# A change to a kernel

A Trainium2 kernel in Tile. Each change is traced through the code before it is run; then its result is given, and at the end why.

## The inputs

From the reference program:

~~~python
D_MODEL = 1024
BATCH = 1
SEQ = 512
DEPTH = 1
LRU_WIDTH = 1024
LRU_HEADS = 16
LRU_HEAD_DIM = LRU_WIDTH // LRU_HEADS
LRU_CONV = 4
LRU_C = 8.0
HYENA_WIDTH = 1024
HYENA_ORDER = 2
HYENA_CONV = 3
FILTER_EMB = 33
FILTER_BANDS = (FILTER_EMB - 1) // 2
FILTER_HIDDEN = 64
DECAY_FAST = 0.3
DECAY_SLOW = 1.5
DECAY_TARGET = 1e-2
N_BRANCHES = 2
IN_COLS = 2 * LRU_WIDTH + (HYENA_ORDER + 1) * HYENA_WIDTH + N_BRANCHES * D_MODEL
N_EXPERTS = 16
CAPACITY_FACTOR = 2
D_FF_EXPERT = 2 * D_MODEL
EPS = 1e-6
kernel_name = "hybrid_rglru_hyena_ecmoe_encoder"
~~~

The reference program's inputs, by name, type and shape:

~~~text
x: float32 [1, 512, 1024]
g_mix: float32 [1, 1024]
w_in: float32 [1, 1024, 7168]
conv_a_w: float32 [1, 4, 1024]
conv_a_b: float32 [1, 1024]
lru_w_r: float32 [1, 2, 16, 64, 64]
lru_b_r: float32 [1, 2, 1024]
lru_w_i: float32 [1, 2, 16, 64, 64]
lru_b_i: float32 [1, 2, 1024]
lru_lambda: float32 [1, 2, 1024]
w_a_out: float32 [1, 1024, 1024]
conv_b_w: float32 [1, 3, 3072]
conv_b_b: float32 [1, 3072]
filt_w1: float32 [1, 33, 64]
filt_b1: float32 [1, 64]
filt_w2: float32 [1, 64, 64]
filt_b2: float32 [1, 64]
filt_w3: float32 [1, 64, 4096]
filt_freq: float32 [1, 2, 64]
filt_bias: float32 [1, 2, 1024]
w_b_out: float32 [1, 1024, 1024]
w_o: float32 [1, 1024, 1024]
g_ffn: float32 [1, 1024]
w_router: float32 [1, 1024, 16]
w_gate: float32 [1, 16, 1024, 2048]
w_up: float32 [1, 16, 1024, 2048]
w_down: float32 [1, 16, 2048, 1024]
g_final: float32 [1024]
~~~

## The kernel

This version passes the check below. Parts that the changes do not touch are left out, as marked.

~~~python
import heapq
import math
from contextlib import ExitStack
import numpy as np
import concourse.bass as bass
import concourse.tile as tile
from concourse import mybir
from concourse._compat import with_exitstack
F32 = mybir.dt.float32
F32R = mybir.dt.float32r
I32 = mybir.dt.int32
AF = mybir.ActivationFunctionType
# ... lines 13 to 16 left out
S = 512
D = 1024
NE = 16
# ... lines 20 to 22 left out
KT = D // 128
CV = {}
_o = 0
for _n, _w in (("g_mix", 8), ("ca_w", 32), ("ca_b", 8), ("b_r", 16), ("b_i", 16), ("lam", 16),
               ("cb_w", 72), ("cb_b", 24), ("fbias", 16), ("g_ffn", 8)):
    CV[_n] = (_o, _w)
    _o += _w
# ... lines 30 to 56 stand in the diff
        self.t = 0
        self.n = 0
        self.q = []
    def at(self, lag, fn):
        heapq.heappush(self.q, (self.t + lag, self.n, fn))
        self.n += 1
    def tick(self):
        self.t += 1
        self.run()
    def run(self):
        while self.q and self.q[0][0] <= self.t:
            heapq.heappop(self.q)[2]()
    def flush(self):
        while self.q:
            self.tick()
def win(ap, dims, off=0):
    return bass.AP(tensor=ap.tensor, offset=ap.offset + off, ap=[list(ap.ap[0])] + [list(d) for d in dims])
@with_exitstack
def block_kernel(ctx, tc, A, out, dbg=None):
    nc = tc.nc
    V, P, T, G, SY = nc.vector, nc.scalar, nc.tensor, nc.gpsimd, nc.sync
# ... lines 78 to 80 left out
    def open_(*names):
        for nm in names:
            side, tags = POOLS[nm]
            opened[nm] = tc.alloc_tile_pool(name=nm, bufs=1, side=side, reuse_waits="tile")
            for t, n in tags.items():
                where[t] = (opened[nm], n)
    def close_(*names):
        for nm in names:
            opened.pop(nm).release()
    dram = ctx.enter_context(tc.tile_pool(name="dr", bufs=1, space=DRAM))
    cnt = [0]
    def t_(shape, dt=F32, nm="t"):
        cnt[0] += 1
        pool, n = where[nm]
        return pool.tile(shape, dt, name=f"{nm}{cnt[0]}", tag=nm, bufs=n)
    def act(out, in_, func=AF.Copy, **kw):
        P.activation(out=out, in_=in_, func=func, **kw)
    def tt(e, out, a, b, op):
        e.tensor_tensor(out=out, in0=a, in1=b, op=op)
    def stt(out, a, s, b, op0, op1):
        V.scalar_tensor_tensor(out=out, in0=a, scalar=s, in1=b, op0=op0, op1=op1)
    def f(ap):
        return ap.bitcast(F32)
    def dump(nm, ap):
        if nm in dbg:
            SY.dma_start(out=dbg[nm], in_=ap)
    df = Defer()
    psx = ExitStack()
    psp = psx.enter_context(tc.tile_pool(name="ps", bufs=8, space=PSUM))
# ... lines 110 to 116 stand in the diff
    ident = t_([128, 128], nm="ident")
    P.dma_start(out=ident, in_=A["ident"])
    cv = t_([128, NCV], nm="cv")
    P.dma_start(out=cv, in_=A["cvec"])
    fpar = t_([128, 4], nm="fpar")
    P.dma_start(out=fpar, in_=A["fpar"])
    zT = t_([33, S], nm="zT")
    P.dma_start(out=zT, in_=A["zT"])
    w1 = t_([33, 64], nm="w1")
    P.dma_start(out=w1, in_=A["fw1"])
    w2 = t_([64, 128], nm="w2")
    P.dma_start(out=w2, in_=A["fw2"])
# ... lines 129 to 131 left out
    def cvr(nm):
        o, w = CV[nm]
        return cv[:, o:o + w]
    wlist = []
    for i in range(8):
        wlist.append(("w_in", 2048 + i * 128))
    for i in range(8):
        wlist.append(("w_in", 3072 + i * 128))
    for i in range(8):
        wlist.append(("w_in", 4096 + i * 128))
# ... lines 142 to 153 stand in the diff
        i = wst["raw"]
        if i >= len(wlist):
            return
        wst["raw"] += 1
        src, c0 = wlist[i]
        r = t_([128, KT, 128], nm="wr")
        SY.dma_start(out=r, in_=A[src][:, c0:c0 + 128].rearrange("(k p) c -> p k c", p=128))
        wraw[i] = r
# ... lines 162 to 172 left out
    def proj(hi, lo):
        h, l = wsp.pop(wst["use"])
        wst["use"] += 1
        p = ps_()
        n = 0
        for a, b in ((h, hi), (l, hi), (h, lo)):
            for k in range(KT):
                T.matmul(p, lhsT=a[:, k, :], rhs=b[k], start=(n == 0), stop=(n == 23))
                n += 1
        return p
    def slot():
        w_raw()
        w_prep()
# ... lines 186 to 217 stand in the diff
        u = t_([128, n], nm="ru")
        V.tensor_scalar(m, ssq, 1.0 / D, EPS, op0=ALU.mult, op1=ALU.add)
        act(r, m, AF.Sqrt)
        V.reciprocal(out=r, in_=r)
        tt(V, u, r, r, ALU.mult)
# ... lines 223 to 233 left out
    hT2 = t_([128, 2, KT, S], F32R, nm="hT2")
    hTh = [hT2[:, 0, k, :] for k in range(KT)]
    hTl = [hT2[:, 1, k, :] for k in range(KT)]
    for k in range(KT):
        p = ps_()
        for i in range(4):
# ... lines 240 to 367 stand in the diff
        stt(o[:, 1:S], p[:, 0:S - 1], cvs("cb_w", ch), o[:, 1:S], ALU.mult, ALU.add)
        stt(o[:, 0:S - 1], p[:, 1:S], cvs("cb_w", 48 + ch), o[:, 0:S - 1], ALU.mult, ALU.add)
        return o
    eoT = {}
    def fold(z):
        eo = t_([128, 2, 256], nm="eo")
# ... lines 374 to 376 left out
    def eo_trans(n, i, eo):
        key = (n, i // 2)
        if i % 2 == 0:
            eoT[key] = (t_([128, 4, 256], F32R, nm="eoh"), t_([128, 4, 256], F32R, nm="eol"))
        hi, lo = eoT[key]
        p = ps_()
        for q in range(4):
            T.transpose(p[:, q * 128:(q + 1) * 128], eo[:, q // 2, (q % 2) * 128:(q % 2 + 1) * 128], ident)
        pv = p.rearrange("p (q c) -> p q c", q=4)
        c0 = (i % 2) * 128
        act(hi[:, :, c0:c0 + 128], pv)
        tt(V, lo[:, :, c0:c0 + 128], pv, f(hi)[:, :, c0:c0 + 128], ALU.subtract)
    def job_prep(n, j):
        k_load(n, j)
        for i in (2 * j, 2 * j + 1):
            eo = fold(zt[n, i])
            df.at(2, lambda i=i, eo=eo: eo_trans(n, i, eo))
    Ks, Y = {}, {}
    def k_load(n, j):
        kv = kd[n, j].rearrange("p (a b) -> p a b", a=4)
        ks = []
        for fc in range(4):
            k = t_([128, 768], nm="K")
            P.dma_start(out=k, in_=kv[:, fc, :])
            ks.append(k)
        Ks[n, j] = ks
    def fwd(n, j):
        hi, lo = eoT.pop((n, j))
        k = Ks.pop((n, j))
        ys = []
        for fc in range(4):
            p = ps_()
            for q in range(2):
                tab = (FC, FS)[q]
# ... lines 411 to 416 left out
            def post(p=p, fc=fc):
                pr = t_([128, 2, 512], nm="pr")
                tt(V, pr, win(p, [[0, 2], [1, 512]]), win(k[fc], [[256, 2], [1, 512]]), ALU.mult)
                y = t_([128, 2, 256], nm="y")
                tt(G, y, pr[:, :, 0:256], pr[:, :, 256:512], ALU.add)
                yh = t_([128, 512], F32R, nm="yh")
                yl = t_([128, 512], F32R, nm="yl")
                yv = y.rearrange("p a b -> p (a b)")
                act(yh, yv)
                tt(V, yl, yv, f(yh), ALU.subtract)
                ys.append((yh, yl))
            post()
        Y[n, j] = ys
    def inv(n, i):
        ys = Y[n, i // 2]
        p = ps_()
        for q in range(2):
            tab = (IC, IS)[q]
            m = 0
            for a, b in ((0, 0), (1, 0), (0, 1)):
                for fc in range(4):
                    c0 = (1 - q) * 256 + (i % 2) * 128
# ... lines 439 to 443 left out
    def inv_post(n, i, p):
        qs = t_([128, 256], nm="qs")
# ... lines 446 to 448 left out
        tt(V, y[:, 255::-1], p[:, 0:256], qs, ALU.subtract)
        stt(y, zt.pop((n, i)), cvs("fbias", n * 8 + i), y, ALU.mult, ALU.add)
        z = t_([128, S], nm="z")
        tt(G, z, y, gt.pop((n, i)), ALU.mult)
        if n == 0:
            zt[1, i] = z
# ... lines 455 to 486 stand in the diff
        df.at(1, lambda: inv_post(n, i, p))
# ... lines 488 to 559 stand in the diff
            P.dma_start(out=bd[h * 64:h * 64 + 64, :, h * 64:h * 64 + 64],
                        in_=A["lru_wg"][i, h].rearrange("p (g c) -> p g c", g=4))
        slot()
        p = proj(hTh, hTl)
        def post():
            xa = t_([128, S], nm="xa")
            act(xa, p, AF.Identity, scale=cvs("ca_w", 16 + i), bias=cvs("ca_b", i))
            stt(xa[:, 2:S], p[:, 0:S - 2], cvs("ca_w", i), xa[:, 2:S], ALU.mult, ALU.add)
            stt(xa[:, 1:S], p[:, 0:S - 1], cvs("ca_w", 8 + i), xa[:, 1:S], ALU.mult, ALU.add)
# ... lines 569 to 575 stand in the diff
        def post():
            u = t_([128, S], nm="gu")
            act(u, p, AF.Square)
            c1 = math.sqrt(2.0 / math.pi)
            V.tensor_scalar(u, u, c1 * 0.044715, c1, op0=ALU.mult, op1=ALU.add)
            tt(V, u, u, p, ALU.mult)
# ... lines 582 to 595 stand in the diff
        slot()
        p = proj(hTh, hTl)
        def post():
            t = t_([128, S], nm="tg")
# ... lines 600 to 626 stand in the diff
            r = t_([128, KT, 128], nm="wr")
            c0 = q * 256 + j * 128
            SY.dma_start(out=r, in_=A["w_o"][:, c0:c0 + 128].rearrange("(k p) c -> p k c", p=128))
# ... lines 630 to 660 stand in the diff
    P.dma_start(out=slotc, in_=A["slotc"])
    rt = t_([16, 2048], nm="rt")
    sel = rt[:, 0:1024].rearrange("e (p c) -> e p c", p=8)
    P.dma_start(out=sel, in_=A["sel"].rearrange("e (p c) -> e p c", p=8))
    gff = t_([128, D], nm="gff")
    P.dma_start(out=gff, in_=A["g_ffn_b"])
    wr = t_([128, KT, NE], nm="wrt")
    P.dma_start(out=wr, in_=A["w_router"].rearrange("(k p) e -> p k e", p=128))
    wq = []
    for pr in range(8):
# ... lines 671 to 674 left out
    wtile = {}
    wn = [0]
    def e_load(q=SY):
        i = wn[0]
        if i >= len(wq):
# ... lines 680 to 686 stand in the diff
        else:
# ... lines 688 to 707 stand in the diff
            for a, b in ((mh, 0), (mh, 1), (ml, 0)):
                for k in range(KT):
# ... lines 710 to 753 stand in the diff
        T.transpose(p[0:16, i * 128:(i + 1) * 128], aff[:, i, :], ident)
    V.tensor_copy(affT, p[0:16])
    work = t_([16, S], nm="work")
    m8 = t_([16, 8], nm="m8")
    src = affT
    for r in range(8):
        V.max(out=m8, in_=src)
        V.match_replace(out=work, in_to_replace=m8, in_values=src, imm_value=-1.0)
        src = work
    msk = t_([16, S], nm="msk")
    posm = rt[:, 1536:2048]
# ... lines 765 to 771 stand in the diff
    p = ps_()
    for i in range(4):
        T.transpose(p[:, i * 16:(i + 1) * 16], posm[:, i * 128:(i + 1) * 128], ident[0:16, 0:16])
# ... lines 775 to 782 stand in the diff
        cnt[0] += 1
        return ps2.tile(list(shape), F32, name=f"q{cnt[0]}", tag=tag, bufs=bufs)
    def gather(pr):
        pm = t_([128, 4, 128], nm="pm")
# ... lines 787 to 791 left out
        for b in range(2):
            p = p2("m", 2)
            for k in range(4):
                kk = 4 * b + k
# ... lines 796 to 803 left out
        T.matmul(pa, lhsT=sel[:, pr, :], rhs=affT, start=True, stop=True)
        T.matmul(pb, lhsT=sel[:, pr, :], rhs=posm, start=True, stop=True)
# ... lines 806 to 827 left out
    def down_part(pr, c, s, acc):
# ... lines 829 to 832 left out
        st = t_([128, 4, 128], nm="sT")
        act(st.rearrange("p j c -> p (j c)"), p)
        wa, wb = wtile.pop(("w_down", ea, c)), wtile.pop(("w_down", eb, c))
# ... lines 836 to 843 left out
    def scatter(pr, ye, sc, done=None):
# ... lines 845 to 860 left out
    for pr in range(8):
# ... lines 862 to 877 left out
    SY.dma_start(out=gfin, in_=A["g_fin_b"])
    down_part(*prev)
    ye = ye_of(prev[3])
    sf = t_([128, 4], nm="sf")
    def done(i):
        o = hh[:, i, :]
        act(o, xm[:, i, :], AF.Square, accum_out=sf[:, i:i + 1])
        r = rstd_of(sf[:, i:i + 1], 1)
# ... lines 886 to 892 stand in the diff
    L = S
    tl = np.linspace(0.0, 1.0, L, dtype=f32)
    w = (f32(2.0 * math.pi / L) * np.arange(L, dtype=f32)).astype(f32)[:, None]
    fb = np.linspace(1e-4, 15, 16, dtype=f32)[None, :]
    a = (w * fb).astype(f32)
    z = np.concatenate([tl[:, None], np.cos(a), -np.sin(a)], axis=-1).astype(f32)
    dl = np.abs(np.linspace(math.log(1e-2) / 1.5, math.log(1e-2) / 0.3, 1024, dtype=f32))
    decay = np.exp(-(tl[:, None] * dl[None, :]).astype(f32)).astype(f32)
    fr = np.arange(256)
# ... lines 902 to 913 left out
    return {
        "ident": np.eye(128, dtype=f32),
        "zT": np.ascontiguousarray(z[t].T),
        "decay": np.ascontiguousarray(decay[t]),
# ... lines 918 to 925 stand in the diff
    g = {k: np.asarray(v) for k, v in inp.items()}
    def ch(v):
        return v.reshape(-1, 128).T
    cvec = np.concatenate([ch(g["g_mix"]), ch(g["conv_a_w"]), ch(g["conv_a_b"]), ch(g["lru_b_r"]), ch(g["lru_b_i"]),
# ... lines 930 to 957 left out
~~~

## The check

Each version is built for the chip and then run in the instruction-level simulator with its race detector on. The run must end, and the outputs must be finite and agree with the reference within bounds. A version can fail by a data race, a semaphore race, a deadlock, NaN or inf, wrong values, a read of memory that it has not written, or a refusal by the build. The simulator fills memory that was never written with NaN and refuses most reads of bytes that still belong to an earlier tile. Tile gives a tile its slot at its first write; tiles of one tag take their slots in the order in which the code first writes them, while other ready work may be reordered; a deadlock over slots is found when the kernel is built.

## Change 1, to the kernel above

~~~diff
--- before.py
+++ after.py
@@ -30,27 +30,28 @@
 NCV = _o
 POOLS = {
     "base": ("left", dict(ident=1, cv=1, fpar=1, l8=1, l16=1, hb=1, quarter=1, sp=4, spi=1, ssq=1, rm=2, rr=2, ru=2,
-                          iota=1, slotc=1, ssq2=1, aff=1, mx=1, sm=1, m8=1, pT=1, sf=1)),
-    "A": ("left", dict(hT2=1, wr=4, wh=2, wl=2)),
-    "zz": ("left", dict(z=10)),
+                          iota=1, slotc=1, ssq2=1, aff=1, mx=1, sm=1, m8=1, pT=1, sf=1, wrt=1, dmy=1, gw=1)),
+    "A": ("right", dict(hT2=1, wr=4, wh=2, wl=2)),
+    "bx": ("left", dict(bd=2, xa=2)),
+    "zz": ("left", dict(z=9, gx=4)),
     "S": ("left", dict(Sh=1, Sl=1, S0=1)),
     "F0": ("right", dict(x=4, junk=1, zT=1, w1=1, w2=1, sa=1, sk=1, s=2)),
-    "F": ("left", dict(KCh=1, KCl=1, KSh=1, KSl=1, tr=1, wf=1, wb=1, wc=2, wst=2, EDh=8, EDl=8, ed=3, bs=2, Kt=3, dec=4)),
-    "H": ("left", dict(FCh=1, FCl=1, FSh=1, FSl=1, ICh=1, ICl=1, ISh=1, ISl=1, tr=1, K=5, yh=5, yl=5, eoh=2, eol=2,
-                       pr=2, y=2, qs=2, yt=2, eo=3, gx=4)),
-    "mA": ("left", dict(mA=8, tg=4)),
+    "F": ("left", dict(dec=4, wf=1, wb=1, wc=2, wst=4, ed=3, KCh=1, KCl=1, KSh=1, KSl=1, pr=1, EDh=6, EDl=6, bs=2,
+                       kr=3, ki=2)),
+    "H": ("left", dict(FCh=1, FCl=1, FSh=1, FSl=1, ICh=1, ICl=1, ISh=1, ISl=1, K=5, yh=5, yl=5, eoh=2, eol=2,
+                       pr=2, y=2, qs=2, yt=2, eo=2)),
+    "mA": ("left", dict(mA=8, tg=7)),
     "hA": ("left", dict(hAh=8, hAl=8)),
-    "L": ("left", dict(bd=2, la=4, le=4, li=4, lh=4, xa=2, gu=3)),
-    "pers": ("right", dict(xm=1, rt=1, gff=1, wrt=1)),
+    "L": ("left", dict(la=4, le=4, li=4, lh=4, gu=3)),
     "m": ("right", dict(mh=8, ml=8)),
-    "wo0": ("right", dict(woh0=1, wol0=1)),
     "z2": ("left", dict(z2h=8, z2l=8, zr=2)),
-    "wo1": ("right", dict(wr=4, woh1=1, wol1=1, xr=1, jk=1)),
-    "we0": ("left", dict(we0=5)),
+    "pers": ("left", dict(xm=1, rt=1, gff=1)),
+    "xo": ("right", dict(xr=7)),
+    "we0": ("left", dict(we0=4)),
     "T": ("right", dict(hh=1, xe=2, pm=1, sc=2, sg=2, sT=2, ye=1)),
-    "rout": ("right", dict(hT=1, work=1, msk=1)),
+    "rout": ("right", dict(work=1, msk=1)),
     "we1": ("left", dict(we1=2)),
-    "we2": ("left", dict(we2=1)),
+    "we2": ("left", dict(we2=2)),
 }
 class Defer:
     def __init__(self):
@@ -110,7 +111,12 @@
     def ps_():
         cnt[0] += 1
         return psp.tile([128, 512], F32, name=f"ps{cnt[0]}", tag="ps")
-    open_("base", "A", "zz", "S", "F0")
+    open_("base", "A", "bx", "zz", "S", "F0")
+    dmy = t_([128, 1], nm="dmy")
+    V.memset(dmy, 1.0)
+    def preload(func):
+        act(dmy, dmy, func)
+    preload(AF.Sqrt)
     xt = [t_([128, D], nm="x") for _ in range(4)]
     for i in range(4):
         SY.dma_start(out=xt[i], in_=A["x"][i * 128:(i + 1) * 128, :])
@@ -142,12 +148,13 @@
     for i in range(8):
         wlist.append(("w_in", i * 128))
         wlist.append(("w_in", 1024 + i * 128))
-    for i in range(8):
-        wlist.append(("w_in", 5120 + i * 128))
-        wlist.append(("w_a_out", i * 128))
-    for i in range(8):
-        wlist.append(("w_in", 6144 + i * 128))
-        wlist.append(("w_b_out", i * 128))
+    for g0, wo_ in ((5120, "w_a_out"), (6144, "w_b_out")):
+        for i in range(6):
+            wlist.append(("w_in", g0 + i * 128))
+        for i in range(8):
+            wlist.append((wo_, i * 128))
+            if i < 2:
+                wlist.append(("w_in", g0 + (6 + i) * 128))
     wraw, wsp = {}, {}
     wst = {"raw": 0, "prep": 0, "use": 0}
     def w_raw():
@@ -186,32 +193,6 @@
         df.tick()
     for _ in range(4):
         w_raw()
-    def sin_of(p, b, fr, np_):
-        a = t_([np_, S], nm="sa")
-        k = t_([np_, S], nm="sk")
-        V.tensor_scalar(a, p, b, fr, op0=ALU.add, op1=ALU.mult)
-        V.tensor_scalar(k, a, float(1 / (2 * math.pi)), 12582912.0, op0=ALU.mult, op1=ALU.add)
-        V.tensor_scalar(k, k, -12582912.0, None, op0=ALU.add)
-        stt(a, k, -6.28125, a, ALU.mult, ALU.add)
-        stt(a, k, -(2 * math.pi - 6.28125), a, ALU.mult, ALU.add)
-        V.tensor_scalar(a, a, 3.1415925, -3.1415925, op0=ALU.min, op1=ALU.max)
-        s = t_([np_, S], nm="s")
-        act(s, a, AF.Sin)
-        return s
-    p = ps_()
-    T.matmul(p[0:64], lhsT=w1, rhs=zT, start=True, stop=True)
-    s1 = sin_of(p[0:64], fpar[0:64, 0:1], fpar[0:64, 2:3], 64)
-    p = ps_()
-    T.matmul(p, lhsT=w2, rhs=s1, start=True, stop=True)
-    s2 = sin_of(p, fpar[:, 1:2], fpar[:, 3:4], 128)
-    Sh = t_([128, S], F32R, nm="Sh")
-    Sl = t_([64, S], F32R, nm="Sl")
-    act(Sh, s2)
-    tt(V, Sl, s2[0:64], f(Sh)[0:64], ALU.subtract)
-    S0 = t_([64, 128], nm="S0")
-    V.memset(S0, 0.0)
-    V.tensor_scalar(S0[:, 0:1], s2[0:64, 0:1], -1.0, None, op0=ALU.mult)
-    dump("S", s2)
     def rstd_of(ssq, n):
         m = t_([128, n], nm="rm")
         r = t_([128, n], nm="rr")
@@ -240,128 +221,116 @@
             T.transpose(p[:, i * 128:(i + 1) * 128], xt[i][:, k * 128:(k + 1) * 128], ident)
         act(hTh[k], p, AF.Copy, scale=cvs("g_mix", k))
         stt(hTl[k], p, cvs("g_mix", k), f(hTh[k]), ALU.mult, ALU.subtract)
-    close_("F0")
-    open_("F")
-    def table(nm, shape, e):
-        r = t_(shape, nm="tr")
-        P.dma_start(out=r, in_=A[nm].rearrange("p (a b) -> p a b", a=shape[1]))
+    def table(nm, shape):
+        r = t_([128, 2, 512], nm="pr").rearrange("p a b -> p (a b)")
+        P.dma_start(out=r, in_=A[nm])
+        r = r.rearrange("p (a b) -> p a b", a=shape[1])
         h = t_(shape, F32R, nm=nm + "h")
         l = t_(shape, F32R, nm=nm + "l")
         act(h, r)
-        tt(e, l, r, f(h), ALU.subtract)
+        tt(G, l, r, f(h), ALU.subtract)
         return h, l
-    KC = table("KC", [128, 4, 256], V)
-    KS = table("KS", [128, 4, 256], V)
-    dec = [t_([128, D], nm="dec") for _ in range(4)]
-    for i in range(4):
-        SY.dma_start(out=dec[i], in_=A["decay"][i * 128:(i + 1) * 128, :])
-    lam = cvr("lam")
-    l8 = t_([128, 16], nm="l8")
-    l16 = t_([128, 16], nm="l16")
-    n_ = t_([128, 16], nm="sp")
-    k_ = t_([128, 16], nm="sp")
-    e_ = t_([128, 16], nm="sp")
-    q_ = t_([128, 16], nm="sp")
-    ki = t_([128, 16], I32, nm="spi")
-    V.tensor_scalar(n_, lam, -1.0, None, op0=ALU.mult)
-    tt(V, n_, n_, lam, ALU.max)
-    V.tensor_scalar(n_, n_, 86.0, None, op0=ALU.min)
-    V.tensor_scalar(k_, n_, 1.0 / math.log(2.0), 12582912.0, op0=ALU.mult, op1=ALU.add)
-    V.tensor_scalar(k_, k_, -12582912.0, None, op0=ALU.add)
-    stt(n_, k_, -0.693145751953125, n_, ALU.mult, ALU.add)
-    stt(n_, k_, -(math.log(2.0) - 0.693145751953125), n_, ALU.mult, ALU.add)
-    V.tensor_scalar(n_, n_, -1.0, None, op0=ALU.mult)
-    V.memset(e_, 1.0 / 40320.0)
-    for c in (5040.0, 720.0, 120.0, 24.0, 6.0, 2.0, 1.0, 1.0):
-        tt(V, e_, e_, n_, ALU.mult)
-        V.tensor_scalar(e_, e_, 1.0 / c, None, op0=ALU.add)
-    V.tensor_scalar(k_, k_, -8388608.0, 1065353216.0, op0=ALU.mult, op1=ALU.add)
-    V.tensor_copy(ki, k_)
-    tt(V, e_, e_, ki.bitcast(F32), ALU.mult)
-    V.tensor_scalar(q_, e_, 2.0, None, op0=ALU.add)
-    V.reciprocal(out=q_, in_=q_)
-    tt(V, e_, e_, q_, ALU.mult)
-    tt(V, q_, e_, e_, ALU.mult)
-    V.memset(k_, 2.0 / 19.0)
-    for c in (17.0, 15.0, 13.0, 11.0, 9.0, 7.0, 5.0, 3.0, 1.0):
-        tt(V, k_, k_, q_, ALU.mult)
-        V.tensor_scalar(k_, k_, 2.0 / c, None, op0=ALU.add)
-    tt(V, k_, k_, e_, ALU.mult)
-    V.tensor_scalar(n_, lam, -1.0, 0.0, op0=ALU.mult, op1=ALU.max)
-    tt(V, k_, k_, n_, ALU.add)
-    V.tensor_scalar(l8, k_, -4.0, None, op0=ALU.mult)
-    V.tensor_scalar(l16, k_, -8.0, None, op0=ALU.mult)
-    hb = t_([128, 32], nm="hb")
-    V.tensor_scalar(hb[:, 0:16], cvr("b_r"), 0.5, None, op0=ALU.mult)
-    V.tensor_scalar(hb[:, 16:32], cvr("b_i"), 0.5, None, op0=ALU.mult)
-    quarter = t_([128, 1], nm="quarter")
-    V.memset(quarter, 0.25)
+    def sin_of(p, b, fr, np_):
+        a = t_([np_, S], nm="sa")
+        k = t_([np_, S], nm="sk")
+        V.tensor_scalar(a, p, b, fr, op0=ALU.add, op1=ALU.mult)
+        V.tensor_scalar(k, a, float(1 / (2 * math.pi)), 12582912.0, op0=ALU.mult, op1=ALU.add)
+        V.tensor_scalar(k, k, -12582912.0, None, op0=ALU.add)
+        stt(a, k, -6.28125, a, ALU.mult, ALU.add)
+        stt(a, k, -(2 * math.pi - 6.28125), a, ALU.mult, ALU.add)
+        V.tensor_scalar(a, a, 3.1415925, -3.1415925, op0=ALU.min, op1=ALU.max)
+        s = t_([np_, S], nm="s")
+        act(s, a, AF.Sin)
+        return s
+    Sh = t_([128, S], F32R, nm="Sh")
+    Sl = t_([64, S], F32R, nm="Sl")
+    S0 = t_([64, 128], nm="S0")
+    s1 = []
+    def feat1():
+        p = ps_()
+        T.matmul(p[0:64], lhsT=w1, rhs=zT, start=True, stop=True)
+        s1.append(sin_of(p[0:64], fpar[0:64, 0:1], fpar[0:64, 2:3], 64))
+    def feat2():
+        p = ps_()
+        T.matmul(p, lhsT=w2, rhs=s1[0], start=True, stop=True)
+        s2 = sin_of(p, fpar[:, 1:2], fpar[:, 3:4], 128)
+        act(Sh, s2)
+        tt(V, Sl, s2[0:64], f(Sh)[0:64], ALU.subtract)
+        V.memset(S0, 0.0)
+        V.tensor_scalar(S0[:, 0:1], s2[0:64, 0:1], -1.0, None, op0=ALU.mult)
+        dump("S", s2)
     kd = dram.tile([2, 4, 128, 12 * 256], F32, name="kd")
-    def filt_a(n, hf):
+    def filt_load(n, hf):
         wf = t_([128, 512], nm="wf")
         wb = t_([128, 512], nm="wb")
+        c0 = n * 2048 + hf * 512
         for half in range(2):
             o = half * 64
-            c0 = n * 2048 + hf * 512
             SY.dma_start(out=wf[o:o + 64], in_=A["filt_w3"][:, c0:c0 + 512])
             SY.dma_start(out=wb[o:o + 64], in_=A["filt_w3"][:, c0 + 1024:c0 + 1536])
+        return wf, wb
+    def filt_prep(wf, wb):
         parts = []
         for op in (ALU.add, ALU.subtract):
             w = t_([128, 512], nm="wc")
-            tt(V, w, wb, wf, op)
+            tt(G, w, wb, wf, op)
             st = t_([128, 512], F32R, nm="wst")
             act(st, w)
             tt(V, st[64:128], w[64:128], f(st)[64:128], ALU.subtract)
             parts.append(st)
-        res = []
-        for q in range(2):
-            hi, lo = [], []
-            for c in range(4):
+        return parts
+    def filt_a(hf, q, part, wb):
+        hi, lo = [], []
+        for c in range(4):
+            p = ps_()
+            fix = q == 0 and c == 0
+            T.matmul(p, lhsT=Sh[:, c * 128:(c + 1) * 128], rhs=part, start=True, stop=False)
+            T.matmul(p, lhsT=Sl[:, c * 128:(c + 1) * 128], rhs=part[0:64], start=False, stop=not fix)
+            if fix:
+                T.matmul(p, lhsT=S0, rhs=wb[0:64], start=False, stop=True)
+            e = t_([128, 512], nm="ed")
+            tt(V, e, p, dec[c][:, hf * 512:(hf + 1) * 512], ALU.mult)
+            hi.append(t_([128, 512], F32R, nm="EDh"))
+            lo.append(t_([128, 512], F32R, nm="EDl"))
+            act(hi[c], e)
+            tt(G if c % 2 else V, lo[c], e, f(hi[c]), ALU.subtract)
+        return hi, lo
+    def filt_b(n, hf, q, res):
+        hi, lo = res
+        tab = (KC, KS)[q]
+        for fc in range(2):
+            ab = []
+            for par in range(2):
                 p = ps_()
-                fix = q == 0 and c == 0
-                T.matmul(p, lhsT=Sh[:, c * 128:(c + 1) * 128], rhs=parts[q], start=True, stop=False)
-                T.matmul(p, lhsT=Sl[:, c * 128:(c + 1) * 128], rhs=parts[q][0:64], start=False, stop=not fix)
-                if fix:
-                    T.matmul(p, lhsT=S0, rhs=wb[0:64], start=False, stop=True)
-                e = t_([128, 512], nm="ed")
-                tt(V, e, p, dec[c][:, hf * 512:(hf + 1) * 512], ALU.mult)
-                hi.append(t_([128, 512], F32R, nm="EDh"))
-                lo.append(t_([128, 512], F32R, nm="EDl"))
-                act(hi[c], e)
-                tt(G if c % 2 else V, lo[c], e, f(hi[c]), ALU.subtract)
-            res.append((hi, lo))
-        return res
-    def filt_b(n, hf, res):
-        for fc in range(2):
-            K, K2 = (t_([128, 2, 3, 256], nm="Kt") for _ in range(2))
-            for q, tab in ((0, KC), (1, KS)):
-                hi, lo = res[q]
-                ab = []
-                for par in range(2):
-                    p = ps_()
-                    m = 0
-                    for a, b in ((0, hi), (1, hi), (0, lo)):
-                        for c in (2 * par, 2 * par + 1):
-                            T.matmul(p, lhsT=tab[a][:, c, fc * 128:(fc + 1) * 128], rhs=b[c],
-                                     start=(m == 0), stop=(m == 5))
-                            m += 1
-                    ab.append(p)
+                m = 0
+                for a, b in ((0, hi), (1, hi), (0, lo)):
+                    for c in (2 * par, 2 * par + 1):
+                        T.matmul(p, lhsT=tab[a][:, c, fc * 128:(fc + 1) * 128], rhs=b[c],
+                                 start=(m == 0), stop=(m == 5))
+                        m += 1
+                ab.append(p)
+            def post(ab=ab, fc=fc):
                 bs = t_([128, 512], nm="bs")
                 act(bs, ab[1])
-                bv = bs.rearrange("p (j c) -> p j c", j=2)
-                av = ab[0].rearrange("p (j c) -> p j c", j=2)
-                if q == 0:
-                    tt(V, K[:, :, 1, :], av, bv, ALU.add)
-                    tt(V, K2[:, :, 1, :], av, bv, ALU.subtract)
-                else:
-                    tt(V, K[:, :, 2, :], av, bv, ALU.add)
-                    stt(K[:, :, 0, :], av, -1.0, bv, ALU.mult, ALU.subtract)
-                    tt(V, K2[:, :, 0, :], av, bv, ALU.subtract)
-                    stt(K2[:, :, 2, :], av, -1.0, bv, ALU.mult, ALU.add)
-            for g, kk in ((fc, K), (fc + 2, K2)):
-                for j in range(2):
-                    P.dma_start(out=kd[n, 2 * hf + j][:, g * 768:(g + 1) * 768],
-                                in_=kk[:, j].rearrange("p b c -> p (b c)"))
+                for g, ops in ((fc, ALU.add), (fc + 2, ALU.subtract)):
+                    if q == 0:
+                        k = t_([128, 512], nm="kr")
+                        tt(V, k, ab[0], bs, ops)
+                    else:
+                        k = t_([128, 2, 512], nm="ki")
+                        x, y = (1, 0) if ops == ALU.add else (0, 1)
+                        tt(V, k[:, x, :], ab[0], bs, ops)
+                        act(k[:, y, :], k[:, x, :], AF.Copy, scale=-1.0)
+                    def store(k=k, g=g):
+                        for j in range(2):
+                            o = kd[n, 2 * hf + j]
+                            if q == 0:
+                                P.dma_start(out=o[:, g * 768 + 256:g * 768 + 512], in_=k[:, j * 256:(j + 1) * 256])
+                            else:
+                                P.dma_start(out=win(o, [[512, 2], [1, 256]], g * 768),
+                                            in_=k[:, :, j * 256:(j + 1) * 256])
+                    df.at(1, store)
+            df.at(1, post)
     def conv3(p, ch, nm):
         o = t_([128, S], nm=nm)
         act(o, p, AF.Identity, scale=cvs("cb_w", 24 + ch), bias=cvs("cb_b", ch))
@@ -455,32 +424,99 @@
         else:
             P.dma_start(out=z2d[i], in_=z)
     z2d = dram.tile([8, 128, S], F32, name="z2d")
-    Kt = {}
-    w_raw()
+    l8 = t_([128, 16], nm="l8")
+    l16 = t_([128, 16], nm="l16")
+    hb = t_([128, 32], nm="hb")
+    quarter = t_([128, 1], nm="quarter")
+    def decay_rates():
+        lam = cvr("lam")
+        n_ = t_([128, 16], nm="sp")
+        k_ = t_([128, 16], nm="sp")
+        e_ = t_([128, 16], nm="sp")
+        q_ = t_([128, 16], nm="sp")
+        ki = t_([128, 16], I32, nm="spi")
+        V.tensor_scalar(n_, lam, -1.0, None, op0=ALU.mult)
+        tt(V, n_, n_, lam, ALU.max)
+        V.tensor_scalar(n_, n_, 86.0, None, op0=ALU.min)
+        V.tensor_scalar(k_, n_, 1.0 / math.log(2.0), 12582912.0, op0=ALU.mult, op1=ALU.add)
+        V.tensor_scalar(k_, k_, -12582912.0, None, op0=ALU.add)
+        stt(n_, k_, -0.693145751953125, n_, ALU.mult, ALU.add)
+        stt(n_, k_, -(math.log(2.0) - 0.693145751953125), n_, ALU.mult, ALU.add)
+        V.tensor_scalar(n_, n_, -1.0, None, op0=ALU.mult)
+        V.memset(e_, 1.0 / 40320.0)
+        for c in (5040.0, 720.0, 120.0, 24.0, 6.0, 2.0, 1.0, 1.0):
+            tt(V, e_, e_, n_, ALU.mult)
+            V.tensor_scalar(e_, e_, 1.0 / c, None, op0=ALU.add)
+        V.tensor_scalar(k_, k_, -8388608.0, 1065353216.0, op0=ALU.mult, op1=ALU.add)
+        V.tensor_copy(ki, k_)
+        tt(V, e_, e_, ki.bitcast(F32), ALU.mult)
+        V.tensor_scalar(q_, e_, 2.0, None, op0=ALU.add)
+        V.reciprocal(out=q_, in_=q_)
+        tt(V, e_, e_, q_, ALU.mult)
+        tt(V, q_, e_, e_, ALU.mult)
+        V.memset(k_, 2.0 / 19.0)
+        for c in (17.0, 15.0, 13.0, 11.0, 9.0, 7.0, 5.0, 3.0, 1.0):
+            tt(V, k_, k_, q_, ALU.mult)
+            V.tensor_scalar(k_, k_, 2.0 / c, None, op0=ALU.add)
+        tt(V, k_, k_, e_, ALU.mult)
+        V.tensor_scalar(n_, lam, -1.0, 0.0, op0=ALU.mult, op1=ALU.max)
+        tt(V, k_, k_, n_, ALU.add)
+        V.tensor_scalar(l8, k_, -4.0, None, op0=ALU.mult)
+        V.tensor_scalar(l16, k_, -8.0, None, op0=ALU.mult)
+        V.tensor_scalar(hb[:, 0:16], cvr("b_r"), 0.5, None, op0=ALU.mult)
+        V.tensor_scalar(hb[:, 16:32], cvr("b_i"), 0.5, None, op0=ALU.mult)
+        V.memset(quarter, 0.25)
     w_prep()
     def v_slot(i):
         slot()
         p = proj(hTh, hTl)
         df.at(1, lambda: zt.__setitem__((0, i), conv3(p, i, "z")))
-    jobs = [(0, 0), (0, 1), (1, 0), (1, 1)]
-    vi = 0
-    for n, hf in jobs:
-        res = filt_a(n, hf)
-        v_slot(vi)
-        vi += 1
-        filt_b(n, hf, res)
-        v_slot(vi)
-        vi += 1
-    close_("F", "S")
-    open_("H")
-    FC = table("FC", [128, 2, 512], V)
-    FS = table("FS", [128, 2, 512], V)
-    IC = table("IC", [128, 4, 256], V)
-    IS = table("IS", [128, 4, 256], V)
     def x_slot(n, i):
         slot()
         p = proj(hTh, hTl)
         df.at(1, lambda: gt.__setitem__((n, i), conv3(p, 8 * (n + 1) + i, "gx")))
+    feat1()
+    v_slot(0)
+    feat2()
+    close_("F0")
+    open_("F")
+    dec = [t_([128, D], nm="dec") for _ in range(4)]
+    jobs = [(0, 0), (0, 1), (1, 0), (1, 1)]
+    wfb = [filt_load(*jobs[0])]
+    for i in range(4):
+        SY.dma_start(out=dec[i], in_=A["decay"][i * 128:(i + 1) * 128, :])
+    v_slot(1)
+    parts = filt_prep(*wfb[0])
+    KC = table("KC", [128, 4, 256])
+    v_slot(2)
+    KS = table("KS", [128, 4, 256])
+    decay_rates()
+    fill = [lambda i=i: v_slot(i) for i in range(3, 8)] + [lambda i=i: x_slot(0, i) for i in range(2)]
+    for q, (n, hf) in enumerate(jobs):
+        res = filt_a(hf, 0, parts[0], wfb[q][1])
+        if q < 3:
+            wfb.append(filt_load(*jobs[q + 1]))
+        if fill:
+            fill.pop(0)()
+        else:
+            df.tick()
+        filt_b(n, hf, 0, res)
+        df.tick()
+        res = filt_a(hf, 1, parts[1], None)
+        if q < 3:
+            parts = filt_prep(*wfb[q + 1])
+        if fill:
+            fill.pop(0)()
+        else:
+            df.tick()
+        filt_b(n, hf, 1, res)
+        df.tick()
+    df.tick()
+    df.tick()
+    close_("F", "S")
+    open_("H")
+    FC = table("FC", [128, 2, 512])
+    FS = table("FS", [128, 2, 512])
     def inv_slot(n, i):
         df.tick()
         p = inv(n, i)
@@ -488,72 +524,12 @@
     def fwd_slot(n, j):
         df.tick()
         fwd(n, j)
-    cjobs = [(n, j) for n in range(2) for j in range(4)]
-    job_prep(0, 0)
-    x_slot(0, 0)
-    x_slot(0, 1)
-    for q, (n, j) in enumerate(cjobs):
-        fwd_slot(n, j)
-        if q + 1 < 8:
-            job_prep(*cjobs[q + 1])
-            nn, nj = cjobs[q + 1]
-            x_slot(nn, 2 * nj)
-            x_slot(nn, 2 * nj + 1)
-        inv_slot(n, 2 * j)
-        inv_slot(n, 2 * j + 1)
-    df.tick()
-    close_("H", "zz")
-    open_("mA", "hA", "L")
     bds = []
     for b in range(2):
         bd = t_([128, 4, 128], nm="bd")
         G.memset(bd, 0.0)
         bds.append(bd)
-    hAh = [t_([128, S], F32R, nm="hAh") for _ in range(KT)]
-    hAl = [t_([128, S], F32R, nm="hAl") for _ in range(KT)]
-    def lru_gates(i, xa):
-        bd = bds[i % 2]
-        res = {}
-        for d in range(2):
-            for g in range(2):
-                p = ps_()
-                T.matmul(p, lhsT=bd[:, 2 * d + g, :], rhs=xa, start=True, stop=True)
-                res[d, g] = p
-        st = {}
-        for d in range(2):
-            a = t_([128, S], nm="la")
-            e2 = t_([128, S], nm="le")
-            ti = t_([128, S], nm="li")
-            act(e2, res[d, 0], AF.Tanh, scale=0.5, bias=hb[:, d * 8 + i:d * 8 + i + 1])
-            act(ti, res[d, 1], AF.Tanh, scale=0.5, bias=hb[:, 16 + d * 8 + i:16 + d * 8 + i + 1])
-            c4 = l8[:, d * 8 + i:d * 8 + i + 1]
-            c8 = l16[:, d * 8 + i:d * 8 + i + 1]
-            act(a, e2, AF.Exp, scale=c4, bias=c4)
-            act(e2, e2, AF.Exp, scale=c8, bias=c8)
-            V.tensor_scalar(e2, e2, 1.0, None, op0=ALU.min)
-            stt(ti, ti, 1.0, xa, ALU.add, ALU.mult)
-            st[d] = (a, e2, ti)
-        return st
-    def lru_scan(i, st, gl):
-        hs = []
-        for d in range(2):
-            a, e2, ti = st[d]
-            act(e2, e2, AF.Sqrt, scale=-0.25, bias=quarter)
-        for d in range(2):
-            a, e2, ti = st[d]
-            c = 0 if d == 0 else S - 1
-            G.memset(e2[:, c:c + 1], 0.5)
-            tt(G, ti, ti, e2, ALU.mult)
-            h = t_([128, S], nm="lh")
-            if d == 0:
-                V.tensor_tensor_scan(h, a, ti, 0.0, op0=ALU.mult, op1=ALU.add)
-            else:
-                V.tensor_tensor_scan(h[:, ::-1], a[:, ::-1], ti[:, ::-1], 0.0, op0=ALU.mult, op1=ALU.add)
-            hs.append(h)
-        tt(G, hs[0], hs[0], hs[1], ALU.add)
-        stt(hs[0], hs[0], 0.5, gl, ALU.mult, ALU.mult)
-        act(hAh[i], hs[0])
-        tt(V, hAl[i], hs[0], f(hAh[i]), ALU.subtract)
+    xas, gls, lst = {}, {}, {}
     def ax_slot(i):
         bd = bds[i % 2]
         for h in range(2):
@@ -569,7 +545,84 @@
             stt(xa[:, 0:S - 1], p[:, 1:S], cvs("ca_w", 24 + i), xa[:, 0:S - 1], ALU.mult, ALU.add)
             xas[i] = xa
         df.at(1, post)
-    xas, gls = {}, {}
+    cjobs = [(n, j) for n in range(2) for j in range(4)]
+    job_prep(0, 0)
+    df.tick()
+    IC = table("IC", [128, 4, 256])
+    df.tick()
+    IS = table("IS", [128, 4, 256])
+    df.tick()
+    for q, (n, j) in enumerate(cjobs):
+        if q + 1 < 8:
+            job_prep(*cjobs[q + 1])
+        fwd_slot(n, j)
+        if q + 1 < 8:
+            nn, nj = cjobs[q + 1]
+            x_slot(nn, 2 * nj)
+            x_slot(nn, 2 * nj + 1)
+        else:
+            ax_slot(0)
+        inv_slot(n, 2 * j)
+        inv_slot(n, 2 * j + 1)
+    df.tick()
+    df.tick()
+    close_("H", "zz")
+    open_("mA", "hA", "L")
+    hAh = [t_([128, S], F32R, nm="hAh") for _ in range(KT)]
+    hAl = [t_([128, S], F32R, nm="hAl") for _ in range(KT)]
+    def lru_gates(i):
+        xa = xas.pop(i)
+        bd = bds[i % 2]
+        res = {}
+        for d in range(2):
+            for g in range(2):
+                p = ps_()
+                T.matmul(p, lhsT=bd[:, 2 * d + g, :], rhs=xa, start=True, stop=True)
+                res[d, g] = p
+        def post():
+            st = []
+            for d in range(2):
+                e2 = t_([128, S], nm="le")
+                ti = t_([128, S], nm="li")
+                act(e2, res[d, 0], AF.Tanh, scale=0.5, bias=hb[:, d * 8 + i:d * 8 + i + 1])
+                act(ti, res[d, 1], AF.Tanh, scale=0.5, bias=hb[:, 16 + d * 8 + i:16 + d * 8 + i + 1])
+                stt(ti, ti, 1.0, xa, ALU.add, ALU.mult)
+                st.append((e2, ti))
+            for d in range(2):
+                e2, ti = st[d]
+                a = t_([128, S], nm="la")
+                c4 = l8[:, d * 8 + i:d * 8 + i + 1]
+                c8 = l16[:, d * 8 + i:d * 8 + i + 1]
+                act(a, e2, AF.Exp, scale=c4, bias=c4)
+                act(e2, e2, AF.Exp, scale=c8, bias=c8)
+                V.tensor_scalar(e2, e2, 1.0, None, op0=ALU.min)
+                st[d] = (a, e2, ti)
+            df.at(1, lambda: lru_mult(i, st))
+        df.at(1, post)
+    def lru_mult(i, st):
+        for d in range(2):
+            a, e2, ti = st[d]
+            act(e2, e2, AF.Sqrt, scale=-0.25, bias=quarter)
+            c = 0 if d == 0 else S - 1
+            G.memset(e2[:, c:c + 1], 0.5)
+            tt(G, ti, ti, e2, ALU.mult)
+        df.at(1, lambda: lru_scan(i, st))
+    def lru_scan(i, st):
+        hs = []
+        for d in range(2):
+            a, e2, ti = st[d]
+            h = t_([128, S], nm="lh")
+            if d == 0:
+                V.tensor_tensor_scan(h, a, ti, 0.0, op0=ALU.mult, op1=ALU.add)
+            else:
+                V.tensor_tensor_scan(h[:, ::-1], a[:, ::-1], ti[:, ::-1], 0.0, op0=ALU.mult, op1=ALU.add)
+            hs.append(h)
+        tt(G, hs[0], hs[0], hs[1], ALU.add)
+        df.at(1, lambda: lru_out(i, hs[0]))
+    def lru_out(i, h):
+        stt(h, h, 0.5, gls.pop(i), ALU.mult, ALU.mult)
+        act(hAh[i], h)
+        tt(V, hAl[i], h, f(hAh[i]), ALU.subtract)
     def ag_slot(i):
         slot()
         p = proj(hTh, hTl)
@@ -582,14 +635,12 @@
             act(u, u, AF.Tanh)
             stt(u, u, 1.0, p, ALU.add, ALU.mult)
             gls[i] = u
-            st = lru_gates(i, xas.pop(i))
-            df.at(1, lambda: lru_scan(i, st, gls.pop(i)))
+        lru_gates(i)
         df.at(1, post)
     for i in range(8):
-        ax_slot(i)
+        if i:
+            ax_slot(i)
         ag_slot(i)
-    df.flush()
-    close_("L")
     mA = [t_([128, S], nm="mA") for _ in range(KT)]
     tg = {}
     def gate_slot(key):
@@ -600,27 +651,53 @@
             act(t, p, AF.Tanh, scale=0.5)
             tg[key] = t
         df.at(1, post)
-    for i in range(8):
-        gate_slot(("A", i))
-        slot()
-        p = proj(hAh, hAl)
-        df.at(1, lambda i=i, p=p: stt(mA[i], tg.pop(("A", i)), 1.0, p, ALU.add, ALU.mult))
+    def branch(key, rhs, post):
+        for i in range(6):
+            gate_slot((key, i))
+        h, l = rhs()
+        for i in range(8):
+            slot()
+            p = proj(h, l)
+            df.at(1, lambda i=i, p=p: post(i, p))
+            if i < 2:
+                gate_slot((key, 6 + i))
+    def post_a(i, p):
+        stt(mA[i], tg.pop(("A", i)), 1.0, p, ALU.add, ALU.mult)
+    def rhs_a():
+        df.run()
+        return hAh, hAl
+    branch("A", rhs_a, post_a)
     df.flush()
-    close_("hA")
-    open_("pers", "m", "wo0", "z2")
+    close_("L", "hA")
+    open_("z2", "m")
     z2h, z2l = [], []
-    for i in range(8):
-        z = t_([128, S], nm="zr")
-        P.dma_start(out=z, in_=z2d[i])
-        h = t_([128, S], F32R, nm="z2h")
-        l = t_([128, S], F32R, nm="z2l")
-        act(h, z)
-        tt(V, l, z, f(h), ALU.subtract)
-        z2h.append(h)
-        z2l.append(l)
     mh = [t_([128, S], F32R, nm="mh") for _ in range(KT)]
     ml = [t_([128, S], F32R, nm="ml") for _ in range(KT)]
-    wor = {}
+    def z2_load(i):
+        z = t_([128, S], nm="zr")
+        SY.dma_start(out=z, in_=z2d[i])
+        def post():
+            h = t_([128, S], F32R, nm="z2h")
+            l = t_([128, S], F32R, nm="z2l")
+            act(h, z)
+            tt(V, l, z, f(h), ALU.subtract)
+            z2h.append(h)
+            z2l.append(l)
+        df.at(2, post)
+    def post_b(i, p):
+        t = tg.pop(("B", i))
+        stt(t, t, 1.0, p, ALU.add, ALU.mult)
+        tt(V, t, t, mA[i], ALU.add)
+        act(mh[i], t, AF.Copy, scale=0.5)
+        stt(ml[i], t, 0.5, f(mh[i]), ALU.mult, ALU.subtract)
+    for i in range(6):
+        gate_slot(("B", i))
+        z2_load(i)
+        if i >= 4:
+            z2_load(2 + i)
+    df.tick()
+    df.tick()
+    wor, wo = {}, {}
     def wo_load(q):
         rs_ = []
         for j in range(2):
@@ -630,31 +707,29 @@
             rs_.append(r)
         wor[q] = rs_
     def wo_prep(q):
-        h = t_([128, KT, 256], F32R, nm=f"woh{q % 2}")
-        l = t_([128, KT, 256], F32R, nm=f"wol{q % 2}")
+        v = hT2[:, q % 2].rearrange("p k c -> p (k c)").rearrange("p (a k c) -> p a k c", a=2, k=KT)
+        h, l = v[:, 0], v[:, 1]
         for j, r in enumerate(wor.pop(q)):
             c = slice(j * 128, (j + 1) * 128)
             act(h[:, :, c], r)
             tt(V if j else G, l[:, :, c], r, f(h)[:, :, c], ALU.subtract)
-        return h, l
+        wo[q] = h, l
     for i in range(8):
-        gate_slot(("B", i))
         slot()
         p = proj(z2h, z2l)
-        def post(i=i, p=p):
-            t = tg.pop(("B", i))
-            stt(t, t, 1.0, p, ALU.add, ALU.mult)
-            tt(V, t, t, mA[i], ALU.add)
-            act(mh[i], t, AF.Copy, scale=0.5)
-            stt(ml[i], t, 0.5, f(mh[i]), ALU.mult, ALU.subtract)
-        df.at(1, post)
+        df.at(1, lambda i=i, p=p: post_b(i, p))
+        if i < 2:
+            gate_slot(("B", 6 + i))
+        if i in (4, 5):
+            wo_load(i - 4)
+        if i == 6:
+            wo_prep(0)
+        if i == 7:
+            wo_prep(1)
+    df.flush()
+    close_("z2", "mA", "bx")
+    open_("pers", "we0", "xo")
     xm = t_([128, 4, D], nm="xm")
-    wo_load(0)
-    wo = {0: wo_prep(0)}
-    df.flush()
-    close_("z2", "mA", "A")
-    open_("wo1", "we0")
-    wo_load(1)
     iota64 = t_([128, 64], nm="iota")
     P.dma_start(out=iota64, in_=A["iota64"])
     slotc = t_([128, 1], nm="slotc")
@@ -680,7 +755,7 @@
             return
         wn[0] += 1
         nm, e, c = wq[i]
-        tag = "we0" if i % 8 < 5 else "we1" if i % 8 < 7 else "we2"
+        tag = "we0" if i % 8 < 4 else "we1" if i % 8 < 6 else "we2"
         if nm == "w_down":
             t = t_([128, 4, 1024], nm=tag)
             q.dma_start(out=t, in_=A[nm][e, c * 512:(c + 1) * 512, :].rearrange("(k p) d -> p k d", p=128))
@@ -688,20 +763,37 @@
             t = t_([128, KT, 512], nm=tag)
             q.dma_start(out=t, in_=A[nm][e, :, c * 512:(c + 1) * 512].rearrange("(k p) f -> p k f", p=128))
         wtile[nm, e, c] = t
-    for _ in range(3):
+    for _ in range(4):
         e_load(P)
+    gw = t_([128, KT, NE], nm="gw")
+    tt(V, gw, wr, win(cv, [[1, KT], [0, NE]], CV["g_ffn"][0]), ALU.mult)
     ssq2 = t_([128, 4, 4], nm="ssq2")
-    jk = t_([128, 256], nm="jk")
+    pl = ps_()
+    plv = pl[:, 0:64].rearrange("p (i e) -> p i e", i=4)
+    def logits_of(q):
+        x2 = t_([128, KT, 128], nm="wr").rearrange("p k c -> p (k c)").rearrange("p (a c) -> p a c", a=2)
+        for k in (2 * q, 2 * q + 1):
+            p = ps_()
+            for i in range(4):
+                T.transpose(p[:, i * 128:(i + 1) * 128], xm[:, i, k * 128:(k + 1) * 128], ident)
+            xT = x2[:, k % 2, :]
+            if k % 2:
+                act(xT, p)
+            else:
+                V.tensor_copy(xT, p)
+            for i in range(4):
+                T.matmul(plv[:, i, :], lhsT=xT[:, i * 128:(i + 1) * 128], rhs=gw[:, k, :],
+                         start=(k == 0), stop=(k == KT - 1))
+    preload(AF.Sqrt)
     for q in range(4):
-        if q < 3:
-            wo[q + 1] = wo_prep(q + 1)
         if q < 2:
             wo_load(q + 2)
-            e_load(P)
         w = wo.pop(q)
         cs = slice(q * 256, (q + 1) * 256)
-        xr = t_([128, 4, 256], nm="xr")
-        P.dma_start(out=xr, in_=A["x"][:, cs].rearrange("(i p) d -> p i d", p=128))
+        xrs = []
+        for i in range(4):
+            xrs.append(t_([128, 256], nm="xr"))
+            SY.dma_start(out=xrs[i], in_=A["x"][i * 128:(i + 1) * 128, cs])
         for i in range(4):
             p = ps_()[:, 0:256]
             n = 0
@@ -710,44 +802,35 @@
                     T.matmul(p, lhsT=a[k][:, i * 128:(i + 1) * 128], rhs=w[b][:, k, :],
                              start=(n == 0), stop=(n == 23))
                     n += 1
-            tt(V, xm[:, i, cs], p, xr[:, i, :], ALU.add)
-            act(jk, xm[:, i, cs], AF.Square, accum_out=ssq2[:, q, i:i + 1])
+            tt(V, xm[:, i, cs], p, xrs[i], ALU.add)
+            act(xrs[i], xm[:, i, cs], AF.Square, accum_out=ssq2[:, q, i:i + 1])
+            if i == 1 and q > 0:
+                logits_of(q - 1)
+        if q < 2:
+            wo_prep(q + 2)
+    logits_of(3)
     dump("xm", xm)
-    close_("wo1", "wo0", "m")
-    open_("T", "rout", "we1")
-    for _ in range(2):
-        e_load(P)
     for q in range(1, 4):
         tt(V, ssq2[:, 0, :], ssq2[:, 0, :], ssq2[:, q, :], ALU.add)
     rs2 = rstd_of(ssq2[:, 0, :], 4)
-    hh = t_([128, 4, D], nm="hh")
-    for i in range(4):
-        stt(hh[:, i, :], xm[:, i, :], rs2[:, i:i + 1], gff, ALU.mult, ALU.mult)
-    hT = t_([128, KT, S], nm="hT")
-    for k in range(KT):
-        p = ps_()
-        for i in range(4):
-            T.transpose(p[:, i * 128:(i + 1) * 128], hh[:, i, k * 128:(k + 1) * 128], ident)
-        if k % 2:
-            act(hT[:, k, :], p)
-        else:
-            V.tensor_copy(hT[:, k, :], p)
+    preload(AF.Exp)
+    close_("xo", "m", "A")
+    open_("T", "rout")
     aff = t_([128, 4, NE], nm="aff")
-    pl = ps_()
-    plv = pl[:, 0:64].rearrange("p (i e) -> p i e", i=4)
-    for i in range(4):
-        for k in range(KT):
-            T.matmul(plv[:, i, :], lhsT=hT[:, k, i * 128:(i + 1) * 128], rhs=wr[:, k, :],
-                     start=(k == 0), stop=(k == KT - 1))
     mx = t_([128, 4], nm="mx")
     V.tensor_reduce(out=mx, in_=plv, axis=AX.X, op=ALU.max)
-    V.tensor_scalar(mx, mx, -1.0, None, op0=ALU.mult)
+    stt(mx, mx, -1.0, rs2, ALU.mult, ALU.mult)
     sm = t_([128, 4], nm="sm")
     for i in range(4):
-        act(aff[:, i, :], plv[:, i, :], AF.Exp, bias=mx[:, i:i + 1], accum_out=sm[:, i:i + 1])
+        act(aff[:, i, :], plv[:, i, :], AF.Exp, scale=rs2[:, i:i + 1], bias=mx[:, i:i + 1],
+            accum_out=sm[:, i:i + 1])
     V.reciprocal(out=sm, in_=sm)
     for i in range(4):
         V.tensor_scalar(aff[:, i, :], aff[:, i, :], sm[:, i:i + 1], None, op0=ALU.mult)
+    hh = t_([128, 4, D], nm="hh")
+    for i in range(4):
+        act(hh[:, i, :], xm[:, i, :], AF.Copy, scale=rs2[:, i:i + 1])
+        tt(G, hh[:, i, :], hh[:, i, :], gff, ALU.mult)
     affT = rt[:, 1024:1536]
     p = ps_()
     for i in range(4):
@@ -765,7 +848,6 @@
     V.tensor_scalar(msk, work, 0.0, None, op0=ALU.is_lt)
     V.tensor_tensor_scan(posm, msk, msk, 0.0, op0=ALU.add, op1=ALU.max)
     tt(V, posm, posm, msk, ALU.mult)
-    V.tensor_scalar(posm, posm, -1.0, None, op0=ALU.add)
     dump("affT", affT)
     dump("posm", posm)
     pT = t_([128, 4, NE], nm="pT")
@@ -775,8 +857,9 @@
     V.tensor_copy(pT.rearrange("p i e -> p (i e)"), p[:, 0:64])
     psx.close()
     close_("rout")
-    open_("we2")
-    e_load(P)
+    open_("we1", "we2")
+    for _ in range(4):
+        e_load(P)
     ps2 = ctx.enter_context(tc.tile_pool(name="ps2", bufs=1, space=PSUM))
     gx = ExitStack()
     def p2(tag, bufs, shape=(128, 512)):
@@ -886,7 +969,7 @@
         stt(o, xm[:, i, :], r, gfin, ALU.mult, ALU.mult)
         SY.dma_start(out=out[i * 128:(i + 1) * 128, :], in_=o)
     scatter(7, ye, sc, done)
-    close_("we2", "we1", "we0", "base", "T", "pers")
+    close_("we2", "we1", "we0", "pers", "base", "T")
 def _tables():
     t = np.concatenate([np.arange(0, S, 2), np.arange(1, S, 2)])
     f32 = np.float32
@@ -918,8 +1001,8 @@
         "KC": pack(np.cos(ang), 4), "KS": pack(np.sin(ang), 4),
         "FC": pack(np.cos(af), 2), "FS": pack(np.sin(af), 2),
         "IC": pack(np.cos(af).T / 512, 4), "IS": pack(np.sin(af).T / 512, 4),
-        "iota64": np.ascontiguousarray(np.broadcast_to(np.arange(64, dtype=f32), (128, 64))),
-        "slotc": np.ascontiguousarray((np.arange(128) % 64).astype(f32)[:, None]),
+        "iota64": np.ascontiguousarray(np.broadcast_to(np.arange(1, 65, dtype=f32), (128, 64))),
+        "slotc": np.ascontiguousarray((np.arange(128) % 64 + 1).astype(f32)[:, None]),
         "sel": sel.reshape(16, -1),
     }
 def _arrays(inp):
~~~

### Trace

1. Hunks in order.
   - POOLS: sides and counts change (z=9, eo=2, tg=7); `bx`, `xo` and base tags `wrt`, `dmy`, `gw` appear; `hT`, `jk`, `wo0`, `wo1` go.
   - `preload` on `dmy`. `wlist` reordered.
   - Sin features and decay rates become functions; filters split into q halves with deferred stores to `kd`.
   - Convolution loop: `job_prep` moves ahead of `fwd_slot`; `ax_slot(0)` moves into the last trip.
   - LRU becomes a chain of deferred stages; gates run six ahead.
   - `w_o` pieces go into `hT2`; z2 loads are deferred.
   - Router logits come from `xm` and `gw`, accumulated in one PSUM tile `pl` during the `w_o` loop; softmax scale becomes `rs2`.
   - `posm` loses its -1; `iota64` and `slotc` gain 1.

2. Is SBUF exceeded in the filter phase? Per partition: `A` = 32 + 16 + 8 + 8 = 64 KiB (wh and wl taken as 4 KiB each from their use in `proj`). `F` = 16 dec + 2 + 2 + 4 wc + 8 wst + 6 ed + 16 tables + 4 pr + 12 + 12 + 4 bs + 6 kr + 8 ki = 100 KiB. `zz` 26, `bx` 8, `S` 4.5 KiB. Base, padded to 32 bytes, comes to about 4288 bytes. The sum is 202.5 * 1024 + 4288 = 211648 bytes against about 208 KiB (the figure the Trainium skill's SBUF page gives). It fits by about 1,200 bytes.

3. `H` = 32 tables + 15 K + 20 yh/yl + 16 eoh/eol + 8 pr + 4 y + 2 qs + 4 yt + 4 eo = 105 KiB, with yt taken as 2 KiB. With 64 + 26 + 8 that is 203 KiB + 4288 = 212160 bytes, about 700 under. Later: at `xo`, 28 pers + 64 we0 + 32 m + 64 A + 7 xo + 4.2 is about 199 KiB. Stack order holds: left is base, bx, zz, S, F, and each close takes the tops.

4. Do the weights still match their uses? Slot s loads raw 4+s, prepares 1+s and uses s. Uses: v 0..2, then `fill` gives v 3..7, x(0,0), x(0,1) in seven pops of eight; the convolution loop adds 14 x slots. Then ax(0), ag(0), ax(1), ... and per branch six gates, out 0, gate 6, out 1, gate 7, outs 2..7. `wlist` has exactly that order, 72 entries. Matched.

5. Can K=5 deadlock now that `k_load(0,1)` is coded before `fwd(0,0)`? Tiles 1..4 belong to (0,0), tile 5 has a slot, and tiles 6..8 need tiles 1..3 released by the V multiply in `fwd(0,0)`. That multiply needs `eoT[0,0]`, produced after two of the three ticks, and no K beyond 4. The `act(yh, yv)` coded after the K DMAs is ready work that may go ahead of a DMA lacking a slot, so no slot cycle is formed.

6. z=9: eight zt[0,i], then zt[1,0] takes the ninth; zt[1,1] takes the slot of zt[0,0], last read by `stt` in `inv_post(0,0)`. For n=1, eight live plus one new, again nine. gx=4: (0,0)..(0,3) live; (0,4) is written one tick after the x slot, after `inv_post(0,1)` popped its gate. Both counts hold.

7. Is `hAh` written before `branch` reads it? `lru_gates(7)` at tick t gives post t+1, mult t+2, scan t+3, out t+4; six gate slots pass before `rhs()`. `gls[7]` is set at t+1, ahead of its pop. tg=7: at the seventh gate, the slot's tick has run `post_a(0)`, so at most seven are live.

8. Does `wo_prep(0)` overwrite `hT2` while it is needed? The last `proj(hTh, hTl)` is gate 7 at i=1; `wo_prep(0)` is at i=6. `wo_prep(2)` comes after the matmuls of q=0 in code, and the dependency on the tile orders it. `rearrange` gives 2*8*256 = 4096 = 8*512 elements. Closed.

9. `logits_of`: does the moved accumulation in `pl` survive? The lines: `pl = ps_()`, `plv = pl[:, 0:64].rearrange("p (i e) -> p i e", i=4)`, then `for k in (2 * q, 2 * q + 1)` outside `for i in range(4)`, with `T.matmul(plv[:, i, :], ..., start=(k == 0), stop=(k == KT - 1))`. One [128, 512] fp32 tile is one 2 KiB bank; the four groups sit at columns 0-15, 16-31, 32-47, 48-63, all on 128 partitions. The removed code ran i outside and k inside, so each group had finished before the next one started.
   The Trainium skill's PSUM page says that a first matmul clears the written bits of the whole bank over the quadrants written, that data stays, and that a later matmul overwrites where the bit is clear.
   - k=0, i=0: clears the bank, writes columns 0-15, sets their bits.
   - k=0, i=1: clears the bank, bits of 0-15 included; sets 16-31. i=2 and i=3 do the same. After i=3 only 48-63 are set.
   - k=1, i=0: start is False and the bits of 0-15 are clear, so it overwrites; the k=0 product is lost. i=1 and i=2 likewise. i=3 has its bits set and adds.
   - k=2 to k=7: all bits set, all add.
   Rows 0..383 therefore have logits over k=1..7; rows 384..511 over k=0..7.

10. Does anything repair this? `pl` has no memset, and engine writes do not set the bits anyway. The transposes and `w_o` matmuls between use other `ps_()` tiles, hence other banks. `V.tensor_reduce(out=mx, in_=plv, ...)` reads the sums as they stand. No line adds the k=0 part back. The lost part is 128 of 1024 features, finite numbers, so neither NaN nor an unwritten read arises: each column was written.

11. What follows from it? `aff` for three quarters of the tokens is a softmax of truncated logits; `V.max` and `match_replace` pick the 64 tokens per expert from it, so both the choice and the gate weights change. Other interleavings: `inv` finishes q=0 in its half before q=1 starts, and `filt_b` uses one tile per group. Neither shares the fault.

12. The rest: `mx` times -rs2 with `scale=rs2` is the same softmax shift; `gw` is written from `wr` and `cv` before `logits_of(0)`; the +1 in `iota64` and `slotc` balances the removed -1 in `posm`, as far as the printed lines show. Forecast: the build and run should end without a race, and the output should be finite but wrong, since the k=0 logits of rows 0..383 are lost on every schedule.

Verdict before the run: it gives wrong values (chance of passing: 4 in 100).

### Result

The version deadlocked.

~~~text
DeadlockException: Deadlock detected!
Tile wf167_726 (needed by I-728, InstDMACopy from kernel.py::269) is waiting for a slot of tag 'wf' of pool 'F' (bufs=1); all of that tag's slots are held by wf98_471.
Tile kr115_554 (needed by I-555, InstTensorTensor from kernel.py::100) is waiting for a slot of tag 'kr' of pool 'F' (bufs=3); all of that tag's slots are held by kr111_546, kr112_548, kr114_552.
If the tiles on a line above must be live at the same time, raise bufs= for their tag or give some of them another tag.
  line 1037, in kernel: with tile.TileContext(nc) as tc:
~~~

## Why change 1 failed

Another version passed the same check. Against the failing version (the hunks that bear on the fault; 7 others are left out):

~~~diff
--- before.py
+++ after.py
@@ -321,15 +321,13 @@
                         x, y = (1, 0) if ops == ALU.add else (0, 1)
                         tt(V, k[:, x, :], ab[0], bs, ops)
                         act(k[:, y, :], k[:, x, :], AF.Copy, scale=-1.0)
-                    def store(k=k, g=g):
-                        for j in range(2):
-                            o = kd[n, 2 * hf + j]
-                            if q == 0:
-                                P.dma_start(out=o[:, g * 768 + 256:g * 768 + 512], in_=k[:, j * 256:(j + 1) * 256])
-                            else:
-                                P.dma_start(out=win(o, [[512, 2], [1, 256]], g * 768),
-                                            in_=k[:, :, j * 256:(j + 1) * 256])
-                    df.at(1, store)
+                    for j in range(2):
+                        o = kd[n, 2 * hf + j]
+                        if q == 0:
+                            SY.dma_start(out=o[:, g * 768 + 256:g * 768 + 512], in_=k[:, j * 256:(j + 1) * 256])
+                        else:
+                            SY.dma_start(out=win(o, [[512, 2], [1, 256]], g * 768),
+                                         in_=k[:, :, j * 256:(j + 1) * 256])
             df.at(1, post)
     def conv3(p, ch, nm):
         o = t_([128, S], nm=nm)
@@ -681,8 +680,7 @@
             l = t_([128, S], F32R, nm="z2l")
             act(h, z)
             tt(V, l, z, f(h), ALU.subtract)
-            z2h.append(h)
-            z2l.append(l)
+            z2h[i], z2l[i] = h, l
         df.at(2, post)
     def post_b(i, p):
         t = tg.pop(("B", i))
@@ -781,9 +779,15 @@
                 act(xT, p)
             else:
                 V.tensor_copy(xT, p)
-            for i in range(4):
-                T.matmul(plv[:, i, :], lhsT=xT[:, i * 128:(i + 1) * 128], rhs=gw[:, k, :],
-                         start=(k == 0), stop=(k == KT - 1))
+        p = ps_()
+        for i in range(4):
+            for a in range(2):
+                T.matmul(p[:, i * 16:(i + 1) * 16], lhsT=x2[:, a, i * 128:(i + 1) * 128], rhs=gw[:, 2 * q + a, :],
+                         start=(a == 0), stop=(a == 1))
+        if q == 0:
+            V.tensor_copy(lg, p[:, 0:64])
+        else:
+            tt(V, lg, lg, p[:, 0:64], ALU.add)
     preload(AF.Sqrt)
     for q in range(4):
         if q < 2:
~~~

The message's `kr` line decides. In `filt_b` with q == 0, each of the two `post` calls writes two `kr` tiles: `for g, ops in ((fc, ALU.add), (fc + 2, ALU.subtract))`. Both posts carry `df.at(1, post)` and run in one tick, so four `kr` tiles are written. Their readers, the stores, are pushed one tick later by `df.at(1, store)`. `kr=3` holds kr111, kr112 and kr114; kr115 needs a slot that only a store can free.

That next tick comes only after `filt_a(hf, 1, ...)`. Its `tt(V, e, p, dec...)` follows kr115 on V; `act(hi[c], e)`, which precedes the `P.dma_start` stores, needs `e`. Likely the stores sit behind this work on the ACT queue; the message does not name that pair.

The `wf` line looks like a consequence: wf98 (by the name count, job 1's load) is read by `tt(G, w, wb, wf, op)`, coded behind G work that also needs `e`. `ki=2` has the same pattern in the q == 1 half, not run.

The repair drops the `store` closure and issues `SY.dma_start` straight after each write, so the code places kr111's read before kr115's write and the queue no longer holds ACT work. No printed hunk changes `kr=3`, so it is the new order and queue of the reads that remove the cycle.

On a chip. The build stops while the instructions are being ordered, so no program exists and nothing reaches a chip.

The trace in hindsight. Step 1 named the deferred stores to `kd` and step 2 added bytes ("6 kr + 8 ki"), but no step counted the `kr` or `ki` tiles that the code writes before the deferred `store`. Counting tiles per tick against `kr=3` before `df.at(1, store)` would have shown four writes ahead of the first store.

Step 5 assumed that ready work passes whatever lacks a slot; this build shows that in this kernel such overtaking cannot be counted on.

Step 9's loss of the k=0 products follows from the PSUM page's zero-region rule, though not run. The passing version closes each group over two `a` before the next starts and adds the sums into `lg`, so it lacks that fault.

The z2 loads were also missed: trips 4 and 5 call `z2_load(i)` and `z2_load(2 + i)`, so the appends run 0, 1, 2, 3, 4, 6, 5, 7 and blocks 5 and 6 meet the wrong weight rows (not run). The passing version writes `z2h[i], z2l[i] = h, l`. Step 12's forecast that the build and run would end was false: the build stopped at the deadlock, so the wrong values it forecast were never reached.

To carry over. When a change defers the read that frees a tile, count how many tiles of that tag the code writes before the first deferred read is issued, and compare with `bufs`; check which engine's queue the read stands on.
